# A change to a kernel

A Trainium2 kernel in Tile. Each change is traced through the code before it is run; then its result is given, and at the end why.

## The inputs

From the reference program:

~~~python
D_MODEL = 1024
BATCH = 1
SEQ = 256
DEPTH = 1
CTX_LEN = 256
GRID_W = 64
EPS = 1e-6
ATT_HEADS = 8
ATT_KV_HEADS = 2
ATT_GROUP = ATT_HEADS // ATT_KV_HEADS
HEAD_DIM = 128
ROPE_PAIRS_PER_AXIS = HEAD_DIM // 4
ROPE_THETA = 10000.0
Q_BLOCK = 128
GLA_HEADS = 4
GLA_DK = 64
GLA_DV = 128
GLA_RANK = 16
GLA_TAU = 16.0
GLA_CHUNK = 64
HY_WIDTH = 512
HY_ORDER = 2
HY_BANDS = 16
HY_EMB = 1 + 2 * HY_BANDS
HY_FFN = 64
HY_DECAY_SLOW = -math.log(1e-2) / 1.5
HY_DECAY_FAST = -math.log(1e-2) / 0.3
N_EXPERTS = 16
N_GROUPS = 4
EXPERTS_PER_GROUP = N_EXPERTS // N_GROUPS
TOP_K = 2
D_EXPERT = 512
N_BRANCH = 3
ATT_Q_W = ATT_HEADS * HEAD_DIM
ATT_KV_W = ATT_KV_HEADS * HEAD_DIM
GLA_K_W = GLA_HEADS * GLA_DK
GLA_V_W = GLA_HEADS * GLA_DV
KV_SPLITS = (ATT_KV_W, ATT_KV_W, GLA_K_W, GLA_V_W, 2 * GLA_RANK)
REST_SPLITS = (ATT_Q_W, GLA_K_W, GLA_V_W, 3 * HY_WIDTH, N_BRANCH * D_MODEL)
N_KV_COLS = sum(KV_SPLITS)
N_IN = N_KV_COLS + sum(REST_SPLITS)
DEPTH_2 = 2
PLE_DIM = 256
def setup_inputs(seed=0):
    out = dict(first_inputs(seed))
    for name, value in second_inputs(seed + 1).items():
        if name != "x":
            out[name + "_2"] = value
    return out
def setup_inputs(seed=0):
    import zlib
    import numpy as np
    out = dict(_drawn_inputs(seed))
    spreads = {}
    factors = {'q_norm_g': 8.0,
     'k_norm_g': 8.0,
     'gla_ba': 8.0,
     'gla_norm_g': 5.134,
     'hy_conv_b': 4.454,
     'hy_pos_b1': 8.0,
     'hy_sin_freq': 8.0,
     'hy_pos_b2': 5.719,
     'hy_decay': 2.85,
     'ab_q_norm_2': 8.0,
     'ab_kv_norm_2': 8.0,
     'c_subln_2': 8.0,
     'ffn_conv_b_2': 8.0}
    for name, (base, spread) in spreads.items():
        noise = np.random.default_rng([zlib.crc32(name.encode()), seed]).standard_normal(out[name].shape)
        drawn = base * np.exp(spread * noise) if base else spread * noise
        out[name] = jnp.asarray(drawn.astype(out[name].dtype))
    for name, factor in factors.items():
        out[name] = (out[name] * factor).astype(out[name].dtype)
    return out
~~~

## The kernel

This version passes the check below. Parts that the changes do not touch are left out, as marked.

~~~python
import math
from contextlib import ExitStack
import numpy as np
import concourse.bass as bass
import concourse.tile as tile
from concourse import mybir
F32 = mybir.dt.float32
F32R = mybir.dt.float32r
I32 = mybir.dt.int32
AF = mybir.ActivationFunctionType
OP = mybir.AluOpType
AX = mybir.AxisListType.X
# ... lines 13 to 34 left out
    same = (s // 64) == (t // 64)
# ... lines 36 to 50 left out
    one["slots"] = np.tile(np.arange(64)[None, :] / 16 + 1, (128, 1))
# ... lines 52 to 89 left out
    cols, groups, at, n = {}, {}, [], 0
# ... lines 91 to 179 left out
    for i in range(2):
        for k in ("ln_mix", "ln_ffn"):
            out[f"{k}_gb{i}"] = np.ascontiguousarray(np.concatenate([I[f"{k}_g_2"][i], I[f"{k}_b_2"][i]]))[None]
    return {k: np.ascontiguousarray(v) for k, v in out.items()}
PAR = [("c", 16), ("b_mod1", 16), ("norm1_g", 8), ("conv_w", 36), ("conv_b", 12), ("router_w", 128), ("subln", 1)]
for _i in range(2):
    PAR += [(f"fconv_w{_i}", 66), (f"fconv_b{_i}", 22)]
ROW_A = [("kg", 128), ("kgs", 128), ("qg", 128), ("qgs", 128)]
ROW_R = [("router_b", 16)]
ROW_B = [("ab_q_g", 384), ("ab_kv_g", 256)]
def offsets(spec):
    out, n = {}, 0
    for k, w in spec:
        out[k] = slice(n, n + w)
        n += w
    return out, n
PCOLS, NPAR = offsets(PAR)
ROWS = {"row_a": offsets(ROW_A), "row_r": offsets(ROW_R), "row_b": offsets(ROW_B)}
C_ORDER = ((0, 0), (0, 1), (1, 0), (0, 2), (1, 1), (0, 3), (1, 2), (1, 3))
def stream_order():
    o = []
    def add(name, lo, hi, kt, cols, cut="k"):
        for i in range(lo, hi):
            o.append((name, i, kt, cols, cut))
    add("mod1", 0, 8, 1, 2048, None)
    add("w_aq", 0, 4, 4, 512)
    add("w_kv", 0, 2, 4, 512)
    add("w_gkq", 0, 2, 4, 512)
    add("w_gv", 0, 2, 4, 512)
    add("w_ga", 0, 1, 8, 32, "")
    m2 = 0
    def mod2():
        nonlocal m2
        add("mod2", m2, m2 + 1, 1, 2048, None)
        m2 += 1
    for b in range(3):
        for j in range(4):
            add("w_brg", 4 * (2 - b) + j, 4 * (2 - b) + j + 1, 8, 256, "c")
            if (b, j) in MOD2_BRG:
                mod2()
            if b == 1 and j == 1:
                add("w_gog", 0, 2, 4, 512)
        if b == 0:
            add("w_hyu", 0, 6, 8, 256, "c")
        for j in range(2 if b else 4):
            if b:
                add("w_br_gla" if b == 1 else "w_br_hy", j, j + 1, 4, 512, "c")
            else:
                add("w_br_att", j, j + 1, 8, 256, "c")
            if (b, j) in MOD2_BR:
                mod2()
    for q in range(4):
        add("w_out", q, q + 1, 2, 1024, None if q in WHOLE else "c")
    for e in range(N_EXP):
        add("moe_gu", 4 * e, 4 * e + 4, 2, 1024, None)
        if e > 1 and e % 2 == 0 or e == N_EXP - 1:
            g = (e - 1) // 2
            for i in (0, 2, 1, 3):
                add("moe_down", 4 * g + i, 4 * g + i + 1, 2, 1024, None)
    add("ab_c", 0, 4, 4, 336)
    add("ab_a", 0, 2, 4, 512)
    add("ab_q", 0, 2, 3, 384, "3")
    add("ab_kv", 0, 1, 2, 1024)
    add("ab_a", 2, 6, 4, 512)
    add("ab_out", 2, 4, 2, 1024, "c")
    add("ab_out", 0, 2, 2, 1024, "c")
    for i in range(2):
        if i:
            for w, n in C_ORDER:
                if w:
                    add("c_v", n, n + 1, 8, 256)
                else:
                    add("c_qk", 2 * n, 2 * n + 2, 4, 512)
            add("c_out", 0, 4, 2, 1024, "c")
        add(f"ple_proj{i}", 0, 1, 2, 1024)
        for j in range(11):
            add(f"ffn_gate{i}", j, j + 1, 8, 256, "c")
            add(f"ffn_up{i}", j, j + 1, 8, 256, "c")
            if j in range(1, 9):
                add(f"ffn_down{i}", j - 1, j, 2, 1024)
# ... lines 260 to 269 stand in the diff
AHEAD = {None: 3, "last": 5}
MOD2_BRG = {(b, j) for b in range(3) for j in range(4) if (b, j) < (2, 2)}
MOD2_BR = {(b, j) for b in range(2) for j in range(2 if b else 4)}
NEAR = 4
WHOLE = {1, 3}
class Clocked:
    now = {"P": 0.0, "S": 0.0, "V": 0.0}
    there, last, table = {}, 0.0, None
    def __init__(self, engine, kind):
        self.engine, self.kind = engine, kind
    def __getattr__(self, name):
        f = getattr(self.engine, name)
        if "dma" in name:
            return f
        def call(*args, **kw):
            aps = [x for x in (*args, *kw.values()) if hasattr(x, "tensor") and hasattr(x, "shape")]
            k = self.kind
            n = math.prod(aps[0].shape[1:])
            if k == "P":
                fast = len(aps) > 2 and aps[2].dtype == F32R and n >= 256
                cost = n / 2400 * (1 if fast else 4)
            else:
                if "in_" in kw or len(aps) > 1:
                    n = max(n, math.prod(aps[1].shape[1:]))
                cost = (0.07 + n / 960 if k == "V" else 0.06 + n / 1150) + (0.18 if "accum_out" in kw else 0)
                if k == "S" and args[2] not in (Clocked.table, AF.Copy, AF.Identity, AF.Square, AF.Abs):
                    Clocked.table = args[2]
                    cost += 1.3
            t = Clocked.now[k]
            for x in aps[1:]:
                at, by = Clocked.there.get(x.tensor.name, (0, k))
                t = max(t, at + (0.0 if k == by == "P" else 0.13))
            t += cost
            Clocked.now[k] = t
            Clocked.there[aps[0].tensor.name] = (t, k)
            if k != "P":
                Clocked.last = max(Clocked.last, t)
            return f(*args, **kw)
        return call
class Side:
    def __init__(self):
        self.jobs = []
    def add(self, gen, beside=None):
        self.jobs.append([gen, max(Clocked.now["S"], Clocked.now["V"]) + 0.15, beside])
        return gen
    def next(self):
        a = self.jobs[:2]
        return a[1] if len(a) > 1 and a[1][2] is a[0][0] and a[1][1] < a[0][1] else a[0]
    def step(self, job=None):
        job = job or self.next()
        Clocked.last = 0.0
        wait = next(job[0], self)
        if wait is self:
            self.jobs.remove(job)
        elif wait:
            job[1] = Clocked.now["P"] + wait
        else:
            job[1] = Clocked.last + 0.15
    def tick(self):
        if self.jobs and Clocked.now["P"] >= self.next()[1]:
            self.step()
    def finish(self, g):
        while any(j[0] is g for j in self.jobs):
            self.step(next((j for j in self.jobs[:2] if j[0] is g and j[2] is self.jobs[0][0]), None))
def program(ctx, tc, A, out, dump=None):
    nc = tc.nc
    dump = dump or (lambda *a: None)
    ctx.enter_context(tc.manual_schedule())
    sb = ctx.enter_context(tc.tile_pool(name="sb", bufs=1))
    pp = ctx.enter_context(tc.tile_pool(name="pp", bufs=8, space=PSUM))
    V, S, G, P = nc.vector, nc.scalar, nc.gpsimd, nc.tensor
    V, S, P = Clocked(V, "V"), Clocked(S, "S"), Clocked(P, "P")
    Clocked.now.update(P=0.0, S=0.0, V=0.0)
    Clocked.there.clear()
    uid = [0]
    def T(shape, name, dt=F32, tag=None):
        n = 4
        for s in shape[1:]:
            n *= s
        if tag is None:
            for t, lim in (("us", 128), ("uh", 512), ("u1", 1024), ("u2", 2048), ("u4", 4096), ("u8", 8192)):
# ... lines 351 to 354 left out
        t = sb.tile(list(shape), dt, tag=tag, bufs=BUFS.get(tag, 1), name=f"{name}{uid[0]}")
# ... lines 356 to 364 left out
        t = pp.tile([128, 512], F32, tag="ps", bufs=8, name=f"{name}{uid[0]}")
        return t
    def mm3(ps, aH, aL, bH, bL, start, stop):
        P.matmul(ps, aH, bH, start=start, stop=False)
        P.matmul(ps, aH, bL, start=False, stop=False)
        P.matmul(ps, aL, bH, start=False, stop=stop)
# ... lines 371 to 375 left out
    def rsqrt(v, n, tag="us"):
# ... lines 377 to 399 left out
    def load(depth=None):
        at = order[pieces[min(pos["take"], len(pieces) - 1)][0]]
        at = "last" if at[0][:8] == "ffn_down" and at[1] >= LAST else at[0]
        while pos["raw"] < len(order):
            i = pos["raw"]
            name, b, kt, cols, _ = order[i]
            if len(raws) >= (depth or (RAW_MOE + 2 if at[:3] == name[:3] == "moe" else RAW.get(at, RAW[None]))):
                break
            if len(raws) >= RAW_MOE + 2:
                raws[i] = [T([128, cols], "raw", tag="u4") for _ in range(kt)]
                for k, t in enumerate(raws[i]):
                    nc.sync.dma_start(t, A[name][b][:, k * cols:k * cols + cols])
            else:
                t = T([128, kt, cols], "raw", tag="u8")
                nc.sync.dma_start(t.rearrange("p k c -> p (k c)"), A[name][b])
                raws[i] = t if name[:3] != "moe" else [t[:, k] for k in range(kt)]
            pos["raw"] += 1
# ... lines 417 to 422 left out
    def stream(depth=0):
        load()
        here = pieces[min(pos["take"], len(pieces) - 1)][0]
        depth = depth or ahead_of(*order[here][:2])
        while order[here][0] not in ("mod1", "moe_gu", "moe_down") and pos["split"] < len(pieces) and len(halves) <= depth:
# ... lines 428 to 431 left out
            if cut is not None:
# ... lines 433 to 442 left out
                if u == n - 1:
                    raws.pop(i)
                    load()
# ... lines 446 to 454 left out
        ps = {m: PS() for m in mts}
        at, n, kept = 0, nk * cut, []
# ... lines 457 to 482 left out
        ps = {(n, m): PS() for n in range(2) for m in range(2)}
# ... lines 484 to 517 left out
    def load_consts(g, eng):
        sp = CSPAN[g]
        t = T([128, sp.stop - sp.start], "c_" + g, tag={"base": "c_base", "win": "u4"}.get(g))
# ... lines 521 to 532 left out
    fl = {k: T(shape, k, tag=tag) for k, shape, tag in (
        ("pos_w1", [33, 64], "uh"), ("pos_v", [64, 3], "us"), ("pos_w2", [64, 64], "uh"), ("decay", [128, 512], None),
# ... lines 535 to 551 left out
    load(4)
# ... lines 553 to 641 left out
        ps = PS()
# ... lines 643 to 717 left out
    mods = T([128, 16, 2], "mods", tag="us")
    V.tensor_tensor(mods.rearrange("p (j c) s -> p j c s", c=4), psm.rearrange("p (c j s) -> p j c s", c=4, j=4)[:, :, :, 0:2],
                    Pc("b_mod1").rearrange("p (j c) -> p j c", c=4).unsqueeze(3).to_broadcast([128, 4, 4, 2]), op=OP.add)
    amod = T([128, 8, 2], "amod", tag="us")
# ... lines 722 to 895 left out
    ps = PS()
# ... lines 897 to 900 left out
    def gla():
        load_consts("gla", S)
        gain = T([128, 128], "gain", tag="uh")
        S.dma_start(gain, bcast(A["gla_g"], 128))
        wa = T([33, 512], "wa", tag="u2")
# ... lines 906 to 940 left out
        ps = PS()
# ... lines 942 to 1156 left out
    def mod_block(i):
# ... lines 1158 to 1164 left out
        if k == 4:
            st["bm"] = bm = T([128, 512], "bm", tag="u4")
# ... lines 1167 to 1186 left out
    def mod_spread(rows):
# ... lines 1188 to 1200 left out
        if len(mod2) == 2:
# ... lines 1202 to 1205 left out
            st["shifted"] = T([128, 16], "shifted", tag="uh")
# ... lines 1207 to 1226 left out
        if br == "hy":
            xt = T([128, 2, D], "x")
            G.dma_start(xt, A["x"].rearrange("(m p) d -> p m d", p=128))
            mH, mL = T2([128, 8, 256], "m")
        per = 2 if br == "att" else 4
        for i in range(8 // per):
            for j, ps in enumerate(feat_block("w_br_" + br, i, ys, per // 2)):
                c = slice(per * i + 2 * j, per * i + 2 * j + 2)
                p2 = ps.rearrange("p (a t) -> p a t", a=2)
                V.tensor_tensor(g[:, c], p2, g[:, c], op=OP.mult)
                if br != "att":
                    V.tensor_tensor(msum[:, c], msum[:, c], g[:, c], op=OP.add)
                if br == "hy" and 2 * i + j not in WHOLE:
                    split(mH[:, c], mL[:, c], msum[:, c])
            side.tick()
            if (2 - b, i) in MOD2_BR:
                mod_block(n_mod)
                n_mod += 1
        if br == "att":
            msum = g
    dump("mH", mH)
    def lin_sq(name, xs, evac, before=(), quarters=(0, 1, 2, 3), whole=None):
        ps = {(m, n): PS() for m in range(2) for n in range(2)}
        kept = []
        def go(m, n, q, w):
            for k in range(2):
                first, last = q == quarters[0] and k == 0, q == quarters[3] and k == 1
                if whole and q in WHOLE:
                    P.matmul(ps[m, n], whole(2 * q + k, m), w[:, k, n * 512:n * 512 + 512], start=first, stop=last)
                else:
                    h, l = xs(2 * q + k, m)
                    mm3(ps[m, n], h, l, w[0][:, k], w[1][:, k], first, last)
            side.tick()
        for i, q in enumerate(quarters):
            if q in before:
                before[q]()
            if i == 2 and "prepare" in st:
                st.pop("prepare")()
            for n in range(2):
                if n == 0 or not (whole and q in WHOLE):
                    block = take(name, q, n)
                w = (n, q, block)
                go(0, *w)
                if i:
                    kept.append(w)
                else:
                    go(1, *w)
                if i == 3:
                    evac(0, n, ps[0, n])
        for n in range(2):
            for w in kept:
                if w[0] == n:
                    go(1, *w)
            evac(1, n, ps[1, n])
    load_row("row_r", G)
    posi = T([128, 2], "posi", I32)
    G.dma_start(posi, A["pos"])
    lp = T([128, 256], "lamv")
    G.dma_start(lp, bcast(A["lam"], 256))
    g2n = T([128, D], "g2n")
    G.dma_start(g2n, bcast(A["norm2_g"], D))
    rb = T([128, N_EXP], "rb")
    V.tensor_scalar(rb, Rc("router_b"), 0.5, None, op0=OP.add)
    def spread():
        for _ in spreads[1]:
            pass
        V.scalar_tensor_tensor(mod2[2], mod2[2], 1.0, g2n, op0=OP.add, op1=OP.mult)
    x1 = T([128, 2, D], "x1")
    h2s, rs, turned = {}, {}, []
    def ev_out(m, n, ps):
        gate1, shift2, scale2, _ = mod2
        if m and not n:
            turned.extend(turned_half(h2s[0][0], k4) for k4 in range(2))
        c = slice(n * 512, n * 512 + 512)
        if n == 0:
            h2s[m] = T([128, D], "h2"), T([128, 2], "ss2")
        h, ss = h2s[m]
        V.tensor_tensor(x1[:, m, c], ps, gate1[:, c], op=OP.mult)
        V.tensor_tensor(x1[:, m, c], x1[:, m, c], xt[:, m, c], op=OP.add)
        j = T([128, 512], "junk2")
# ... lines 1307 to 1313 stand in the diff
            return
        V.tensor_tensor(ss[:, 0:1], ss[:, 0:1], ss[:, 1:2], op=OP.add)
        rs[m] = rsqrt1(ss[:, 0:1], 1e-6, D)
    def normed2(m, ns=(0, 1)):
        h = h2s[m][0] if 0 in ns else h2s[m]
        h2s[m] = h
        for n in ns:
            c = slice(n * 512, n * 512 + 512)
            V.scalar_tensor_tensor(h[:, c], h[:, c], rs[m], mod2[1][:, c], op0=OP.mult, op1=OP.add)
    pa = [{}, {}]
    def residual(i):
        m, n = divmod(i, 2)
        pa[m][n] = PS("pa")
        P.matmul(pa[m][n], ident, x1[:, m, n * 512:n * 512 + 512], start=True, stop=False)
    psr = PS()
    lin_sq("w_out", xs_of((mH, mL)), ev_out, {3: spread}, whole=lambda k, m: msum[:, k, m * 128:m * 128 + 128])
    engines = [mybir.EngineType.PE, mybir.EngineType.DVE, mybir.EngineType.Activation, mybir.EngineType.SP]
    tc.mark_branch_hint_location("full", "LikelyTaken", engines=engines)
    for k4 in range(2):
        turned.append(turned_half(h2s[1][0], k4))
        if not k4:
            logits(turned, psr[:, 0:16], True, False)
            residual(0)
    logits(turned[2:], psr[:, 16:32], False, True)
    normed2(1, (0,))
    for i in range(1, 3):
        residual(i)
    gate2 = mod2[3]
    dump("x1", x1)
    E3 = [128, 2, N_EXP]
    def R(shape, name):
        return T(shape, name, tag="us")
    sg = R(E3, "scores")
    for m in range(2):
        V.scalar_tensor_tensor(sg[:, m], psr[:, m * 16:m * 16 + 16], rs[m], st["shifted"], op0=OP.mult, op1=OP.add)
    S.activation(sg, sg, AF.Tanh, scale=0.5)
    normed2(1, (1,))
    sel = R(E3, "sel")
    V.scalar_tensor_tensor(sel, sg, 0.5, rb.unsqueeze(1).to_broadcast(E3), op0=OP.mult, op1=OP.add)
    def ahead(v, count):
        n = v.shape[1]
        shape = [128, n, 4, 4]
        a, b = T(shape, "ge"), T(shape, "gt")
        other, own = v.unsqueeze(2).to_broadcast(shape), v.unsqueeze(3).to_broadcast(shape)
        V.tensor_tensor(a, other, own, op=OP.is_gt)
        V.tensor_tensor(b, other, own, op=OP.is_ge)
        V.copy_predicated(a, C("tri").bitcast(I32).rearrange("p (i j) -> p i j", i=4).unsqueeze(1).to_broadcast(shape), b)
        V.tensor_reduce(count, a, axis=AX, op=OP.add)
    cnt = R([128, 8, 4], "cnt")
    s4 = sel.rearrange("p m (g e) -> p (m g) e", e=4)
    ahead(s4, cnt)
    top = R([128, 8, 4], "top")
    V.scalar_tensor_tensor(top, cnt, 1.5, s4, op0=OP.is_lt, op1=OP.mult)
    gs, cg2 = R([128, 8], "gs"), R([128, 8], "cg")
    V.tensor_reduce(gs, top, axis=AX, op=OP.add)
    ahead(gs.rearrange("p (m g) -> p m g", g=4), cg2.rearrange("p (m g) -> p m g", g=4))
    V.tensor_scalar(cnt, cnt, 1.5, None, op0=OP.is_lt)
    mask = R(E3, "mask")
    V.scalar_tensor_tensor(mask.rearrange("p m (g e) -> p (m g) e", e=4), cg2.unsqueeze(2).to_broadcast([128, 8, 4]), 0.5, cnt,
                           op0=OP.is_lt, op1=OP.mult)
    ps = PS()
    mf = mask.rearrange("p m e -> p (m e)")
    P.matmul(ps[:, 0:32], C("up"), mf, start=True, stop=False)
    P.matmul(ps[:, 16:32], C("ones16"), mask[:, 0], start=False, stop=False)
# ... lines 1378 to 1384 stand in the diff
    V.tensor_scalar(most_i, most, 16.0, None, op0=OP.mult)
    rank = R(E3, "rank")
    V.scalar_tensor_tensor(rank.rearrange("p m e -> p (m e)"), ps[:, :32], 1.0, mf, op0=OP.add, op1=OP.mult)
    grouped = {}
    def gather(g):
        dp = T([128, 2, 2, 64], "dp")
        shape = [128, 2, 2, 64]
        V.tensor_tensor(dp, rank[:, :, 2 * g:2 * g + 2].unsqueeze(3).to_broadcast(shape),
                        C("slots").unsqueeze(1).unsqueeze(1).to_broadcast(shape), op=OP.is_equal)
        d = dp.rearrange("p m a s -> p m (a s)")
        yield
        xg = T([128, 8, 2, 64], "xg")
        grouped[g] = xg,
        for k4 in range(2):
            ps = PS()
            for m in range(2):
                for k in range(4):
                    c = slice((k4 * 4 + k) * 128, (k4 * 4 + k) * 128 + 128)
                    P.matmul(ps[:, k * 128:k * 128 + 128], h2s[m][:, c], d[:, m], start=m + k == 0, stop=m + k == 4)
            p4 = ps.rearrange("p (k a s) -> p k a s", k=4, a=2)
            if k4:
                V.tensor_copy(xg[:, 4:], p4)
            else:
                S.activation(xg[:, :4], p4, AF.Copy)
            yield
        ps = PS()
        for m in range(2):
            P.transpose(ps[:, m * 128:m * 128 + 128], d[:, m], ident)
        for a in range(2):
            for m in range(2):
                P.matmul(ps[a * 64:a * 64 + 64, 256:257], d[:, m, a * 64:a * 64 + 64], kept[:, m, 2 * g + a:2 * g + a + 1], start=m == 0, stop=m == 1)
        back, gsl = T([128, 256], "back", F32R), T([128, 1], "gsl")
        S.activation(back, ps[:, :256], AF.Copy)
        V.tensor_copy(gsl, ps[:, 256:257])
        grouped[g] = (xg, back, gsl)
    first = gather(0)
    next(first)
    def weights():
        g, den = R(E3, "gates"), R([128, 2], "den")
        V.tensor_scalar(g, sg, 0.5, 0.5, op0=OP.mult, op1=OP.add)
        V.tensor_tensor(g, mask, g, op=OP.mult)
        V.tensor_reduce(den, g, axis=AX, op=OP.add)
        V.reciprocal(den, den)
        V.tensor_tensor(g, g, den.unsqueeze(2).to_broadcast(E3), op=OP.mult)
        return g
    full = nc.values_load(most_i[0:1, 0:1], min_val=0, max_val=N)
    with tc.If(full > CAP, label="full"):
        gates = weights()
        fT = [h2s[m] for m in range(2)]
        fw = [T([128, 512], "full") for _ in range(2)]
        gu = {(q, m): PS("full") for q in range(2) for m in range(2)}
        hfs, hts = (lambda t: (t[:, 0], t[:, 1]))(T([128, 2, 512], "full")), [T([128, 512], "full") for _ in range(2)]
        turn = [0]
        for m in range(2):
            for k4 in range(2):
                for k in range(4):
                    P.transpose(gu[k4, m][:, k * 128:k * 128 + 128], h2s[m][:, (4 * k4 + k) * 128:(4 * k4 + k) * 128 + 128], ident)
                S.activation(fT[m][:, 512 * k4:512 * k4 + 512], gu[k4, m], AF.Copy)
        for e in range(N_EXP):
            def fetch(k, i, q):
                t = fw[turn[0] % 2]
                turn[0] += 1
                b, c = i // 2, i % 2 * 2 + q
                if k == "down" and b % 2 and e > N_EXP - 3:
                    b, c = 2 * (N_EXP - 2 + q) + 1, e % 2 * 2 + i % 2
                nc.sync.dma_start(t, A["moe_" + k][b, :, c * 512:c * 512 + 512])
                return t
            for k in range(8):
                for q in range(2):
                    w = fetch("gu", 8 * e + k, q)
                    for m in range(2):
                        P.matmul(gu[q, m], fT[m][:, k * 128:k * 128 + 128], w, start=k == 0, stop=k == 7)
            for m in range(2):
                hf, ht, ps = hfs[m], hts[m], gu[0, m]
                S.activation(hf, ps, AF.Silu)
                V.tensor_tensor(hf, hf, gu[1, m], op=OP.mult)
                V.tensor_scalar(hf, hf, gates[:, m, e:e + 1], None, op0=OP.mult)
                for k in range(4):
                    P.transpose(ps[:, k * 128:k * 128 + 128], hf[:, k * 128:k * 128 + 128], ident)
                S.activation(ht, ps, AF.Copy)
# ... lines 1465 to 1481 left out
    def load_p(i):
        st["pt"] = pt = T([128, 2, 256], "pt", tag="u4")
# ... lines 1484 to 1500 left out
        ps = PS()
# ... lines 1502 to 1512 left out
        ps = [PS(), PS()]
# ... lines 1514 to 1544 left out
    for w, n in (("a", 8), ("b", 16)):
        ang = T([128, 2, n], "ang", tag="us")
# ... lines 1547 to 1549 left out
        k = T([128, 2 * n], "rk", tag="us")
# ... lines 1551 to 1556 left out
        c2, s2 = (lambda t: (t[:, 0], t[:, 1]))(T([128, 2, 2, 2, n], "c2", tag="uh"))
# ... lines 1558 to 1565 left out
    pr = T([128, 2, 64], "lamp", tag="u1")
# ... lines 1567 to 1577 left out
        ps = PS()
# ... lines 1579 to 1625 left out
    def rope2(v, w, m, nh):
        c2, s2 = rot[w]
        n = c2.shape[3]
        t = T([128, nh, 2, n], "rp", tag="u1")
# ... lines 1630 to 1640 left out
    def diagonal(r):
        n = r.shape[1]
        d = T([128, n, 128], "diag", tag="u1")
# ... lines 1644 to 1657 left out
        for ps in banks:
# ... lines 1659 to 1662 left out
        ps = PS()
# ... lines 1664 to 1715 left out
    def mixer_ab(x, evac):
# ... lines 1717 to 1777 left out
        ps = {(m, n): PS() for m in range(2) for n in range(2)}
# ... lines 1779 to 1792 left out
        def attention_b():
            bT = {}
            def turned(p):
                bT[p] = T([96, 2, 2, 256], "bT", tag="u8")
# ... lines 1797 to 2007 left out
~~~

## The check

Each version is built for the chip and then run in the instruction-level simulator with its race detector on. The run must end, and the outputs must be finite and agree with the reference within bounds. A version can fail by a data race, a semaphore race, a deadlock, NaN or inf, wrong values, a read of memory that it has not written, or a refusal by the build. The simulator fills memory that was never written with NaN and refuses most reads of bytes that still belong to an earlier tile. Tile gives a tile its slot at its first write; tiles of one tag take their slots in the order in which the code first writes them, while other ready work may be reordered; a deadlock over slots is found when the kernel is built.

## Change 1, to the kernel above

~~~diff
--- before.py
+++ after.py
@@ -260,10 +260,10 @@
         add(f"ffn_down{i}", 8, 11, 2, 1024)
         add(f"ple_gate{i}", 0, 4, 4, 512)
     return o
-BUFS = {"u8": 19, "u4": 8, "u2": 6, "u1": 4, "uh": 4, "us": 7}
+BUFS = {"u8": 18, "u4": 9, "u2": 6, "u1": 4, "uh": 4, "us": 7}
 LAST = 8
 RAW = {None: 3, "last": 2, "mod1": 8, "moe_gu": 9, "moe_down": 9}
-RAW_MOE = 17
+RAW_MOE = 16
 STEPS2 = (1, 1, 1, 0)
 STEPS1 = (1, 2, 2, 0, 0, 1, 0, 2)
 PIECES = {"k": 2, "c": 2, "3": 3, "": 1}
@@ -1307,7 +1307,7 @@
         S.activation(j, x1[:, m, c], AF.Square, accum_out=ss[:, n:n + 1])
         V.tensor_tensor(h[:, c], x1[:, m, c], scale2[:, c], op=OP.mult)
         if m and n:
-            load(RAW_MOE - 2)
+            load(14)
         if not n:
             if m:
                 normed2(0)
@@ -1378,7 +1378,7 @@
     P.matmul(ps[:, 32:48], C("ones16"), mask[:, 0], start=False, stop=False)
     P.matmul(ps[:, 32:48], C("ones16"), mask[:, 1], start=False, stop=True)
     residual(3)
-    load(RAW_MOE + 2 + 1)
+    load(RAW_MOE + 2 + 2)
     most = R([128, 1], "most")
     V.tensor_reduce(most, ps[:, 32:48], axis=AX, op=OP.max)
     most_i = T([128, 1], "mosti", I32, tag="us")
~~~

### Trace

**Step 1. Hunks.**
- Hunk 1: `BUFS` takes tag u8 from 19 to 18 slots and u4 from 8 to 9. `RAW_MOE` goes from 17 to 16. `load` reads it in two places, as the depth limit and as the u8/u4 switch.
- Hunk 2: `load(RAW_MOE - 2)` becomes `load(14)`.
- Hunk 3: `load(RAW_MOE + 2 + 1)` becomes `load(RAW_MOE + 2 + 2)`.

No PSUM bank or hand-written semaphore changes.

**Step 2. Space and arithmetic.** One u8 slot is 8192 bytes per partition and one u4 slot 4096, so the pool shrinks by 4096 bytes. The depth in hunk 2 was 15 and is now 14, which is still `RAW_MOE - 2`. The depth in hunk 3 was 20 and stays 20. The switch `if len(raws) >= RAW_MOE + 2` moves from 19 to 18.

**Step 3. Does `load(14)` fit 18 u8 slots?** It runs in `ev_out` at m = 1, n = 1. `xt` and `x1` have 8192 bytes per partition and so take u8, as do `mH` and `mL`. The final add from `xt` and every `w_out` matmul were issued earlier: `lin_sq` runs all of `kept` for n before `evac(1, n, ...)`. Slots of `xt`, `mH` and `mL` therefore return after instructions that do not depend on the new loads. `x1` is still needed by `residual`, so 14 + 1 = 15 of 18. This fits.

**Step 4. Does `load(20)` overfill u8?** `residual(3)` stands directly above it and issues the last printed read of `x1`. The loop runs:
- First trip: 14 raws held, 14 < 18, a u8 tile `[128, 2, 1024]`.
- Lengths 15, 16 and 17 follow the same way, and the eighteenth raw can take `x1`'s slot once its matmuls finish.
- Length 18: 18 >= 18, so two u4 tiles of 4096 bytes.
- Length 19: two more u4 tiles.
- Length 20: break.

u8 holds 18 raws in 18 slots. The slot wait on `x1` sits behind PE work already issued, which needs none of these loads, so no cycle arises here.

**Step 5. Shape and order of the u4 raws.** In `stream_order`, e = 0, 1, 2 give 12 `moe_gu` items, e = 2 adds four `moe_down`, and e = 3 gives four more `moe_gu`. Entries 18 and 19 (from 0) are the last two of expert 3, with kt = 2 and cols = 1024. The DMA slices `k * cols:k * cols + cols` cover 0:1024 and 1024:2048. A MoE raw in u8 is also kept as a list, `[t[:, k] for k in range(kt)]`, so consumers get a list of two `[128, 1024]` pieces either way.

**Step 6. Do four u4 raws fit in nine slots?** Printed u4 tiles live at hunk 3 are `h2s[0]`, `h2s[1]`, the rows `mod2[1]` (read later by `normed2(1, (1,))`) and `gate2`, taking the rows as 4096 bytes although their allocation is left out. That is four, plus four raws, making eight. `g2n` was last read in `spread`, and `mod2[0]` and `mod2[2]` in `ev_out`. In the `If`, `hfs` is `[128, 2, 512]`, 4096 bytes, by which time `mod2[1]` is finished: 3 + 4 + 1 = 8.

**Step 7. Does `gather` meet a full u4?** `xg` is `[128, 8, 2, 64]`, 4096 bytes. With `xg` for g = 0 and g = 1 both live before expert 3 ends, the count is two `h2`, `gate2`, four raws and two `xg`: exactly nine. A third `xg` would wait on group 0, whose reads stand earlier in program order. The old count was seven of eight, so the margin falls from one slot to none. Whether the expert code in lines 1465 to 1481 holds another u4 tile is not printed.

**Step 8. Later MoE loads.** The limit for `moe` is now 18, so `load` breaks before its u4 branch. With 20 held, new loads begin only at length 17; u8 then has at most 16 raws while the two u4 raws remain, and 18 once they are gone. At the end, names that are not `moe` use `RAW.get(at, ...)`, at most 9. No overflow appears.

**Step 9. Other phases.** One u8 slot fewer applies everywhere: the mod1 depth of 8, halves, `bT`. Those peak counts lie mostly in omitted lines and cannot be formed. Printed depths outside MoE are 2 to 9, well under 18.

**Step 10. Weighing.** Tile orders slot reuse, so a race or stale read is unlikely; a fault would most likely be a slot deadlock. The riskiest access is the eighteenth raw written into the slot of `x1`, closed by `residual(3)` standing before `load(RAW_MOE + 2 + 2)`. The u4 peak of nine is met by the raised `"u4": 9`. The forecast is a pass, with omitted u8 and u4 users as the remaining doubt.

Verdict before the run: it passes the check (chance of passing: 70 in 100).

### Result

The version passed the check.

## Why change 1 passed

A near version deadlocked:

~~~text
DeadlockException: Deadlock detected!
Tile xg717_5939 (needed by I-5949, InstActivation from kernel.py::307) is waiting for a slot of tag 'u4' of pool 'sb' (bufs=8); all of that tag's slots are held by h2621_4033, h2632_4083, mod2618_4021, raw675_4227, raw676_4228, raw677_4231, raw678_4232, xg694_5830.
Tile ps726_5987 (needed by I-5988, InstMatmult from kernel.py::307) is waiting for a slot of tag 'ps' of pool 'pp' (bufs=8); all of that tag's slots are held by pa654_4164, pa657_4182, pa658_4184, pa671_4219, ps718_5940, ps719_5950, ps721_5957, ps723_5973.
[cut]
~~~

From that version to this one:

~~~diff
--- before.py
+++ after.py
@@ -261,5 +261,5 @@
         add(f"ple_gate{i}", 0, 4, 4, 512)
     return o
-BUFS = {"u8": 19, "u4": 8, "u2": 6, "u1": 4, "uh": 4, "us": 7}
+BUFS = {"u8": 18, "u4": 9, "u2": 6, "u1": 4, "uh": 4, "us": 7}
 LAST = 8
 RAW = {None: 3, "last": 2, "mod1": 8, "moe_gu": 9, "moe_down": 9}
@@ -1308,5 +1308,5 @@
         V.tensor_tensor(h[:, c], x1[:, m, c], scale2[:, c], op=OP.mult)
         if m and n:
-            load(15)
+            load(14)
         if not n:
             if m:
~~~

The place most likely to break is the u4 tag while the first two expert groups are gathered. `RAW_MOE = 16` makes `load` switch to u4 at 18 raws. `load(RAW_MOE + 2 + 2)` runs up to 20, so two raws become four u4 tiles.

The near version shows the result with `"u4": 8`. The message lists the holders: h2621, h2632, mod2618 (likely `gate2`), raw675, raw676, raw677, raw678 and xg694. That is eight. Tile xg717 then waits, for an activation that is likely `S.activation(xg[:, :4], p4, AF.Copy)`. The raws likely belong to expert 3 and are freed only by work behind that gather.

The wait of ps726 is likely a consequence. Four `pa` banks belong to `residual`, and the other four `ps` banks cannot all drain while that activation stands.

`"u4": 9` gives xg717 its slot: two h2, one mod, four raws and two xg make nine. The ninth slot is bought with one u8 slot, so these two tags fall from 188416 to 184320 bytes. The 18 u8 slots still match the 18 u8 raws, because `residual(3)` issues the last printed read of `x1` before that load.

The deciding rule, that a tile waits at its first write for a slot of its tag, is stated with the check, and the message confirms it.

On a chip. No chip run of this version is shown, and a pass in the simulator leaves that open.

The trace in hindsight. The forecast was right. Step 7 decided it: its "exactly nine" is the eight holders in the message plus the waiting xg717, so it found the real risk.

One clause of step 6 is false: it has `mod2[1]` "read later by `normed2(1, (1,))`", but that call stands above `load(RAW_MOE + 2 + 2)`, so the last printed read of `mod2[1]` is issued before that load. In program order the count there is three tiles plus four raws, seven and not eight. The slip errs on the safe side and the verdict does not rest on it.

Step 7's recount of the old kernel holds: with one raw in u4, two h2, one mod, two raw tiles and two xg are seven of eight.

Step 6 took the mod rows as 4096 bytes without their allocation; the message lists mod2618 under u4, which confirms the tag. Step 7's open doubt about a further u4 tile in the left-out expert lines, and step 9's doubt about u8 peaks elsewhere, are settled by the pass for this build. Step 7's remark on a third xg rested on left-out lines.

To carry over. When a prefetch limit moves more raw tiles into a smaller tag, count every tile of that tag still live at the next allocation, including the second instance of a pipelined tile such as `xg`, against `bufs`.
